# Hybrid sparse-attention, pooling and memory layer with mixture-of-experts feed-forward

A Trainium2 kernel in raw Bass, and a series of changes to it. Each change is traced through the code, then its result is given.

The front part normalises the input, projects it through weight blocks that the sync engine streams into six ring slots, and forms attention, pooling and memory branches whose gated sum is added into `h_s`. PSUM banks there are handed out by job number, with `bank_filled` counting fills by the tensor engine and `dve_emptied` and `act_emptied` counting evacuations. A router then selects experts, and a loop over `rounds` and `NE` experts gathers up to 64 rows into `xeT`, runs the up projection into banks 0 and 1, the clamped gate product, the down projection into banks 5 and 6, and a put-back through `putT` and `y_s` into banks 4 and 7. The tensor, scalar and vector engines each run this loop on their own queue and meet only through counting semaphores such as `gathered`, `put_ready`, `up_used`, `y_ready`, `put_done` and `added`. After the loop the scalar engine waits on `added` before taking the final norm of `h_s`, which the vector engine scales and the scalar engine stores.

## The inputs

The reference program's inputs, by name, type and shape:

~~~text
x: float32 [1, 256, 1024]
mem: float32 [1, 256, 1024]
norm_mix_g: float32 [1, 1024]
w_in: float32 [1, 1024, 2632]
w_gate: float32 [1, 1024, 3072]
b_gate: float32 [1, 3072]
w_proj_attn: float32 [1, 512, 1024]
w_proj_pool: float32 [1, 256, 1024]
w_proj_mem: float32 [1, 256, 1024]
pool_w_group: float32 [1, 4, 64, 64]
pool_scale: float32 [1, 256]
mem_norm_g: float32 [1, 1024]
w_mem_kv: float32 [1, 1024, 512]
w_out: float32 [1, 1024, 1024]
norm_ffn_g: float32 [1, 1024]
w_router: float32 [1, 1024, 32]
b_router: float32 [1, 32]
w_up: float32 [1, 32, 1024, 2048]
b_up: float32 [1, 32, 2048]
w_down: float32 [1, 32, 1024, 1024]
b_down: float32 [1, 32, 1024]
norm_final_g: float32 [1024]
~~~

## The kernel

This version passes the check below. Parts that the changes do not touch are left out, as marked.

~~~python
from contextlib import ExitStack
import concourse.bass as bass
from concourse import mybir
F32 = mybir.dt.float32
BF16 = mybir.dt.bfloat16
I32 = mybir.dt.int32
ALU = mybir.AluOpType
ACT = mybir.ActivationFunctionType
AX = mybir.AxisListType
P = 128
S = 256
B = S // P
D = 1024
KC = D // P
M = 256
HEADS = 8
IHEADS = 8
MHEADS = 4
HD = 64
ROPE = 16
HALF = ROPE // 2
TOPK = S // 4
G = 4
NE = 32
TOP = 4
FE = 1024
EPS = 1e-6
ALPHA = 1.702
LIMIT = 7.0
SLOTS = 64
MAX_ROUNDS = S // SLOTS
BIG = 3.0e38
TAKEN = -3.4e38
UNSEL = -1.0e30
C_Q, C_K, C_V, C_IQ, C_IK, C_IW, C_U, C_QM = 0, 512, 1024, 1536, 2048, 2112, 2120, 2376
IN_W = 2632
A_W = C_QM - C_IK
GB = 2 * KC + 2
N_CONST = 9
RING_SLOTS = 6
RS = 4096
FRONT = ["A", "IQ", "Q", "K", "V", "QM", "KV", "G0", "G1", "G2", "G3", "G4", "G5", "PA", "PPM", "O0", "O1"]
UP_W = 2 * FE
UP_CHUNKS = D // P
DOWN_W = 2 * D
DOWN_SLOTS = FE // P // 2
# ... lines 47 to 75 left out
JOBS = psum_jobs()
FILLED = {name: n + 1 for n, (name, _) in enumerate(JOBS)}
BANK = {name: n % 8 for n, (name, _) in enumerate(JOBS)}
OWNER = dict(JOBS)
EMPTIED = {}
# ... lines 81 to 83 left out
LAST_USE = {b: FILLED[b, 1] for b in ("A", "IQ", "Q", "K", "V")}
# ... lines 85 to 88 left out
def hybrid_layer_kernel(nc, x, mem, w_in, w_gate, w_proj_attn, w_proj_pool, w_proj_mem, gains, pool_w_group,
# ... lines 90 to 92 left out
    with ctx:
        def sb(name, shape, dt=F32):
            return ctx.enter_context(nc.sbuf_tensor(name, shape, dt))
        def sem(name):
            return ctx.enter_context(nc.semaphore(name))
# ... lines 98 to 144 left out
        def view(area, start, *dims):
            n = 1
            for d in dims:
                n *= d
            flat = area[:].rearrange("p a b -> p (a b)") if len(area.shape) == 3 else area[:]
            flat = flat[:, start:start + n]
            if len(dims) == 2:
                return flat.rearrange("p (a b) -> p a b", a=dims[0])
            if len(dims) == 3:
                return flat.rearrange("p (a b c) -> p a b c", a=dims[0], b=dims[1])
            return flat
# ... lines 156 to 174 left out
        b_rest = view(mem_s, 0, UP_W)
        b_part = misc[:, :].bitcast(BF16)
        b_mid = view(p_s, 0, 1024).bitcast(BF16)
        b_down_s = view(qT, 0, D)
        gf_bc = view(kT, 0, D)
        g2_bc = view(v_s, 0, D)
        glu = view(gate_area, 0, FE // 2)
        lin = view(gate_area, 512, FE // 2)
        sig = view(gate_area, 1024, FE // 2)
        act_s = view(gate_area, 1536, FE // 2)
        xeT = view(gate_area, 4096, KC, SLOTS)
        actT = view(gate_area, 4608, KC // 2, P)
        sel_slot = view(gate_area, 5120, B, SLOTS)
        put = view(gate_area, 5248, B, P)
        putT = view(gate_area, 5504, B, P)
        hot = view(gate_area, 5760, SLOTS // 2).bitcast(BF16)
        y_s = view(pT_s, 0, D)
        fin = mem_s
        psum = ctx.enter_context(nc.psum_tensor("psum", [P, 8, 512], F32))
# ... lines 194 to 201 left out
        got_block = [sem(f"got_block{i}") for i in range(RING_SLOTS)]
        got_up = [sem(f"got_up{i}") for i in range(UP_CHUNKS)]
        got_down = [sem(f"got_down{i}") for i in range(DOWN_SLOTS)]
        bank_filled = sem("bank_filled")
# ... lines 206 to 217 left out
        bias_ready = sem("bias_ready")
        max_ready = sem("max_ready")
        exp_ready = sem("exp_ready")
        p_ready = sem("p_ready")
        merged_ready = sem("merged_ready")
        parts_ready = sem("parts_ready")
        route_max = sem("route_max")
        route_exp = sem("route_exp")
        selected = sem("selected")
        weighted = sem("weighted")
        g_final = sem("g_final")
        route_done = sem("route_done")
        dve_own = sem("dve_own")
        act_own = sem("act_own")
        pool_own = sem("pool_own")
        slots_ready = sem("slots_ready")
        put_ready = sem("put_ready")
        gathered = sem("gathered")
        xe_ready = sem("xe_ready")
        put_turned = sem("put_turned")
        putT_ready = sem("putT_ready")
        up_used = sem("up_used")
        down_used = sem("down_used")
        glu_ready = sem("glu_ready")
        sig_ready = sem("sig_ready")
        act_ready = sem("act_ready")
        act_turned = sem("act_turned")
        actT_ready = sem("actT_ready")
        y_ready = sem("y_ready")
        put_done = sem("put_done")
        added = sem("added")
        stored = sem("stored")
        block = ctx.enter_context(nc.Block())
        def ring_block(n, cols):
            s = (n % RING_SLOTS) * RS
            return ring[:, s:s + KC * cols].rearrange("p (k n) -> p k n", n=cols)
        def rows(w):
            return w.rearrange("(k p) n -> p k n", p=P)
        def block_arrived(eng, name):
            n = FRONT.index(name)
            eng.wait_ge(got_block[n % RING_SLOTS], 16 * (n // RING_SLOTS + 1))
            return n
        def bank(name):
            return psum[:, BANK[name], :]
        def rounds_of(eng):
            return nc.values_load(rounds_i[0:1, 0:1], engines=[eng.engine], min_val=1, max_val=MAX_ROUNDS)
        @block.sync
        def _(sp):
            sp.dma_start(h_s[:], x.rearrange("a (b p) d -> p (a b) d", p=P)).then_inc(got_x, 16)
            win = rows(w_in[0])
            wgt = rows(w_gate[0])
            src = {"A": [(win[:, :, C_IK:C_QM], 0)], "IQ": [(win[:, :, C_IQ:C_IK], 0)], "Q": [(win[:, :, C_Q:C_K], 0)],
                   "K": [(win[:, :, C_K:C_V], 0)], "V": [(win[:, :, C_V:C_IQ], 0)], "QM": [(win[:, :, C_QM:IN_W], 0)],
                   "KV": [(rows(w_mem_kv[0]), 0)], "PA": [(rows(w_proj_attn[0]), 0)],
                   "PPM": [(rows(w_proj_pool[0]), 0), (rows(w_proj_mem[0]), 2048)],
                   "O0": [(rows(w_out[0])[:, :, 0:512], 0)], "O1": [(rows(w_out[0])[:, :, 512:1024], 0)]}
            for g in range(6):
                src[f"G{g}"] = [(wgt[:, :, 512 * g:512 * (g + 1)], 0)]
            for n, name in enumerate(FRONT):
                if n >= RING_SLOTS:
                    sp.wait_ge(bank_filled, LAST_USE[FRONT[n - RING_SLOTS]])
                for ap, at in src[name]:
                    k, cols = ap.shape[1], ap.shape[2]
                    s = (n % RING_SLOTS) * RS + at
                    dst = ring[:, s:s + k * cols].rearrange("p (k n) -> p k n", n=cols)
                    sp.dma_start(dst, ap).then_inc(got_block[n % RING_SLOTS], 16)
            def load_up(e, k):
                sp.dma_start(ring[:, k * UP_W:(k + 1) * UP_W],
                             w_up[0][bass.ds(e, 1), k * P:(k + 1) * P, :].rearrange("a p n -> (a p) n"))\
                  .then_inc(got_up[k], 16)
            def load_down(e, j):
                s = DOWN0 + j * DOWN_W
                sp.dma_start(ring[:, s:s + DOWN_W].rearrange("p (t n) -> p t n", t=2),
                             w_down[0][bass.ds(e, 1), 2 * j * P:2 * (j + 1) * P, :]
                             .rearrange("a (t p) n -> p (a t) n", p=P)).then_inc(got_down[j], 16)
            last = {n % RING_SLOTS: LAST_USE[name] for n, name in enumerate(FRONT)}
            for k in range(UP_CHUNKS):
                sp.wait_ge(bank_filled, last[k // 2])
                load_up(0, k)
            for j in range(DOWN_SLOTS):
                sp.wait_ge(bank_filled, last[4 + j // 2])
                load_down(0, j)
            def expert_weights(e, i):
                for k in range(UP_CHUNKS):
                    sp.wait_ge(up_used, (i - 1) * UP_CHUNKS + k + 1)
                    load_up(e, k)
                for j in range(DOWN_SLOTS):
                    sp.wait_ge(down_used, (i - 1) * DOWN_SLOTS + j + 1)
                    load_down(e, j)
            with sp.Fori(1, NE) as e:
                expert_weights(e, e)
            sp.wait_ge(route_done, 1)
            rounds = rounds_of(sp)
            with sp.If(rounds > 1):
                with sp.Fori(1, rounds) as r:
                    with sp.Fori(0, NE) as e:
                        expert_weights(e, r * NE + e)
            sp.wait_ge(stored, 16 * B)
        @block.gpsimd
        def _(pool):
            own = [0]
            def link(ins):
                own[0] += 1
                ins.then_inc(pool_own, 1)
                pool.wait_ge(pool_own, own[0])
            nc.gpsimd.memset(ones[:], 1.0).then_inc(ones_set, 1)
            pool.wait_ge(got_rope, 16)
            def rotate(t, b, heads, last):
                v = t[:, b, :].rearrange("p (h d) -> p h d", h=heads)
                cc = rope[:, b:b + 1, 0:ROPE].to_broadcast([P, heads, ROPE])
                s1 = rope[:, b:b + 1, ROPE:ROPE + HALF].to_broadcast([P, heads, HALF])
                s2 = rope[:, b:b + 1, ROPE + HALF:2 * ROPE].to_broadcast([P, heads, HALF])
                c, s = rope_t[:, 0, 0:heads, :], rope_t[:, 1, 0:heads, :]
                nc.gpsimd.tensor_tensor(c, v[:, :, 0:ROPE], cc, ALU.mult)
                nc.gpsimd.tensor_tensor(s[:, :, 0:HALF], v[:, :, HALF:ROPE], s1, ALU.mult)
                link(nc.gpsimd.tensor_tensor(s[:, :, HALF:ROPE], v[:, :, 0:HALF], s2, ALU.mult))
                own[0] += 1
                nc.gpsimd.tensor_tensor(v[:, :, 0:ROPE], c, s, ALU.add).then_inc(roped, 1)
                last[0] += 1
                pool.wait_ge(roped, last[0])
                own[0] -= 1
            n = [0]
            for b in range(B):
                pool.wait_ge(dve_emptied, EMPTIED[("A", b)])
                rotate(ik_s, b, 2, n)
            for name, t in (("IQ", iq_s), ("Q", q_s), ("K", k_s)):
                for b in range(B):
                    pool.wait_ge(act_emptied, EMPTIED[(name, b)])
                    rotate(t, b, HEADS, n)
            pool.wait_ge(got_bup, 48)
            pool.wait_ge(bank_filled, FILLED["x2T", 3])
            link(nc.gpsimd.tensor_copy(b_part[0:96, :], b_up_s[0:96, :]))
            link(nc.gpsimd.tensor_tensor(b_rest[0:96, :], b_up_s[0:96, :], b_part[0:96, :], ALU.subtract))
            link(nc.gpsimd.tensor_copy(b_mid[0:96, :], b_rest[0:96, :]))
            link(nc.gpsimd.tensor_tensor(b_rest[0:96, :], b_rest[0:96, :], b_mid[0:96, :], ALU.subtract))
            nc.gpsimd.tensor_copy(b_part[32:64, :], b_mid[32:64, :])
            nc.gpsimd.tensor_copy(b_part[64:96, :], b_rest[64:96, :]).then_inc(parts_ready, 1)
        @block.scalar
        def _(act):
            own = [0]
            def link(ins):
                own[0] += 1
                ins.then_inc(act_own, 1)
                act.wait_ge(act_own, own[0])
# ... lines 362 to 372 left out
            def rms_stats(src, at, sem_in, value):
                if sem_in is not None:
                    act.wait_ge(sem_in, value)
                for b in range(B):
                    ins = nc.scalar.activation(gates_scratch(b), src[:, b, :], ACT.Square,
                                               accum_out=st[:, at + b:at + b + 1])
                return ins
            def gates_scratch(b):
                return view(gate_area, 2048 + 1024 * b, D)
# ... lines 382 to 388 left out
            def empty(name):
                act.wait_ge(bank_filled, FILLED[name])
                return bank(name)
# ... lines 392 to 398 left out
            def copy(name, dst, part=None):
                t = empty(name)
                src_ap = t if part is None else part(t)
                nc.scalar.activation(dst, src_ap, ACT.Copy).then_inc(act_emptied, 1)
            def pair(t):
                return t.rearrange("p (c s) -> p c s", c=2)
# ... lines 405 to 431 left out
            def gate(m):
                t = empty(("gate", m))
                nc.scalar.activation(gates[:, m, :], t[:, 0:S], ACT.Tanh, bias=gate_b[:, m:m + 1], scale=0.5)\
                  .then_inc(act_emptied, 1)
# ... lines 436 to 453 left out
            def copy_pT(n):
                t = empty(("pT", n))
                if n >= 2:
                    act.wait_ge(bank_filled, FILLED["o", n - 2])
                if n < MHEADS:
                    nc.scalar.activation(pT_s[:, n % 2, :], t, ACT.Copy).then_inc(act_emptied, 1)
                else:
                    nc.scalar.activation(pT_s[:, n % 2, 0:S + P], t[:, 0:S + P], ACT.Copy).then_inc(act_emptied, 1)
# ... lines 462 to 473 left out
            act.dma_start(g2_bc, norm_ffn_g.to_broadcast([P, D])).then_inc(got_late, 16)
            link(rms_stats(h_s, 16, dve_emptied, EMPTIED["out", B - 1, 1]))
            nc.scalar.activation(st[:, 20:22], st[:, 16:18], ACT.Sqrt, bias=eps_s[:, 0:1], scale=1.0 / D)\
              .then_inc(squares, 1)
# ... lines 478 to 483 left out
            def take_gathered(i):
                act.wait_ge(gathered, i + 1)
                nc.scalar.activation(xeT, psum[:, 2, :].rearrange("p (k c) -> p k c", k=KC), ACT.Copy)\
                  .then_inc(xe_ready, 1)
            take_gathered(0)
            act.wait_ge(route_done, 1)
            rounds = rounds_of(act)
            with act.Fori(0, rounds) as r:
                with act.Fori(0, NE) as e:
                    i = r * NE + e
                    act.wait_ge(glu_ready, i + 1)
                    nc.scalar.activation(sig, glu, ACT.Sigmoid, scale=ALPHA).then_inc(sig_ready, 1)
                    take_gathered(i + 1)
                    act.wait_ge(put_turned, i + 1)
                    nc.scalar.activation(putT, psum[:, 3, 0:B * P].rearrange("p (b c) -> p b c", b=B), ACT.Copy)\
                      .then_inc(putT_ready, 1)
                    act.wait_ge(act_turned, i + 1)
                    nc.scalar.activation(actT, psum[:, 2, :].rearrange("p (q c) -> p q c", c=P), ACT.Copy)\
                      .then_inc(actT_ready, 1)
                    act.wait_ge(down_used, DOWN_SLOTS * (i + 1))
                    nc.scalar.activation(y_s, psum[:, 5:7, :].rearrange("p a n -> p (a n)"), ACT.Copy)\
                      .then_inc(y_ready, 1)
            act.wait_ge(added, 2 + 4 * NE * rounds)
            link(rms_stats(h_s, 24, None, None))
            nc.scalar.activation(st[:, 28:30], st[:, 24:26], ACT.Sqrt, bias=eps_s[:, 0:1], scale=1.0 / D)\
              .then_inc(squares, 1)
            for b in range(B):
                act.wait_ge(g_final, b + 1)
                act.dma_start(out[0, b * P:(b + 1) * P, :], fin[:, b, :]).then_inc(stored, 16)
        @block.vector
        def _(dve):
            own = [0]
            def link(ins):
                own[0] += 1
                ins.then_inc(dve_own, 1)
                dve.wait_ge(dve_own, own[0])
            nc.vector.memset(eps_s[:], EPS).then_inc(got_eps, 1)
            def scale_rows(dst, src, at, count, gain=None):
                dve.wait_ge(squares, count)
                nc.vector.reciprocal(st[:, at + 6:at + 8], st[:, at + 4:at + 6]).then_inc(inverse, 1)
                dve.wait_ge(inverse, count)
                for b in range(B):
                    if gain is None:
                        ins = nc.vector.tensor_scalar(dst[:, b, :], src[:, b, :], st[:, at + 6 + b:at + 7 + b],
                                                      None, ALU.mult)
                    else:
                        ins = nc.vector.scalar_tensor_tensor(out=dst[:, b, :], in0=src[:, b, :],
                                                             scalar=st[:, at + 6 + b:at + 7 + b], in1=gain,
                                                             op0=ALU.mult, op1=ALU.mult)
                    if count < 4:
                        ins.then_inc(scaled, 1)
                    else:
                        ins.then_inc(g_final, 1)
            def empty(name):
                dve.wait_ge(bank_filled, FILLED[name])
                return bank(name)
            t = empty("gains")
            nc.vector.tensor_copy(gT[:, 0:gains.shape[0]], t[:, 0:gains.shape[0]]).then_inc(dve_emptied, 1)
            scale_rows(xn_area, h_s, 0, 1)
            scale_rows(mem_s, mem_s, 8, 2)
            for b in range(B):
# ... lines 545 to 559 left out
            for h in range(IHEADS):
                dve.wait_ge(act_emptied, EMPTIED["idx", h])
                for b in range(B):
                    cols = slice(b * P, P + b * S)
                    if h == 0:
                        ins = nc.vector.tensor_scalar(idx[:, cols], relu_s[:, h % 2, cols], iw_s[:, b, h:h + 1], None,
                                                      ALU.mult)
                    else:
                        ins = nc.vector.scalar_tensor_tensor(out=idx[:, cols], in0=relu_s[:, h % 2, cols],
                                                             scalar=iw_s[:, b, h:h + 1], in1=idx[:, cols],
                                                             op0=ALU.mult, op1=ALU.add)
                ins.then_inc(relu_used, 1)
                dve.wait_ge(relu_used, h + 1)
            dve.wait_ge(got_const, 16 * N_CONST)
            nc.vector.tensor_tensor(idx[:, 0:P], idx[:, 0:P], causal[:], ALU.add)
            link(nc.vector.tensor_tensor(idx[:, 2 * P:3 * P], idx[:, 2 * P:3 * P], causal[:], ALU.add))
            def take_top(b, first, n):
                cols = slice(b * P, P + b * S)
                for _ in range(first, first + n):
                    link(nc.vector.max(out=top8[:, b, :], in_=idx[:, cols]))
                    link(nc.vector.match_replace(out=idx[:, cols], in_to_replace=top8[:, b, :], in_values=idx[:, cols],
                                                 imm_value=TAKEN))
                if first + n == TOPK // 8:
                    link(nc.vector.tensor_scalar(bias[:, cols], idx[:, cols], (TAKEN - BIG) / 2, UNSEL, ALU.is_gt,
                                                 ALU.mult))
                    d = slice(2 * b * P, (2 * b + 1) * P)
                    link(nc.vector.tensor_tensor(bias[:, d], bias[:, d], causal[:], ALU.add))
            for j in range(2):
                t = empty(("pool", j))
# ... lines 589 to 595 left out
            def maxima(n):
# ... lines 597 to 601 left out
                else:
                    t = empty(("sc", n))
                    dve.wait_ge(exp_ready, n - 1)
                    for b in range(B):
                        cols = slice(b * P, P + b * S)
                        ins = nc.vector.tensor_tensor(lg_s[:, n % 2, cols], t[:, cols], bias[:, cols], ALU.add)
                    ins.then_inc(dve_emptied, 1)
                    dve.wait_ge(dve_emptied, EMPTIED["sc", n])
# ... lines 610 to 615 left out
            def normalise(n):
                dve.wait_ge(exp_ready, n + 1)
                link(nc.vector.reciprocal(sm[:, n % 2, 4:6], sm[:, n % 2, 2:4]))
                for b in range(B):
                    w = M if n < MHEADS else P * (b + 1)
                    ins = nc.vector.tensor_scalar(p_s[:, n % 2, b * S:b * S + w], p_s[:, n % 2, b * S:b * S + w],
                                                  sm[:, n % 2, 4 + b:5 + b], None, ALU.mult)
                ins.then_inc(p_ready, 1)
            def take_o(n):
                t = empty(("o", n))
                lo = HD * (n % 2)
                dst = ymT[lo:lo + HD, n // 2, :] if n < MHEADS else yT_area[lo:lo + HD, (n - MHEADS) // 2, :]
                nc.vector.tensor_copy(dst, t[lo:lo + HD, 0:S]).then_inc(dve_emptied, 1)
            nh = MHEADS + HEADS
            maxima(0)
# ... lines 631 to 641 left out
            for f in range(KC):
                for i in range(3):
                    t = empty(("br", f, i))
                    ins = nc.vector.scalar_tensor_tensor(out=mix_t[:, i, :], in0=gates[:, KC * i + f, :], scalar=1.0,
                                                         in1=t[:, 0:S], op0=ALU.add, op1=ALU.mult)
                    ins.then_inc(dve_emptied, 1)
                dve.wait_ge(dve_emptied, EMPTIED["br", f, 2])
                link(nc.vector.tensor_tensor(mix_t[:, 0, :], mix_t[:, 0, :], mix_t[:, 1, :], ALU.add))
                nc.vector.tensor_tensor(merged[:, f, :], mix_t[:, 0, :], mix_t[:, 2, :], ALU.add)\
                  .then_inc(merged_ready, 1)
                dve.wait_ge(merged_ready, f + 1)
            for b in range(B):
                for hf in range(2):
                    t = empty(("out", b, hf))
                    cols = slice(hf * 512, hf * 512 + 512)
                    nc.vector.scalar_tensor_tensor(out=h_s[:, b, cols], in0=t, scalar=0.5, in1=h_s[:, b, cols],
                                                   op0=ALU.mult, op1=ALU.add).then_inc(dve_emptied, 1)
            dve.wait_ge(got_late, 48)
            scale_rows(xn2, h_s, 16, 3, g2_bc)
            nc.vector.memset(rt[:, :, 0:TOP], BIG)
            nc.vector.tensor_copy(expert_b[:], expert_f[:])
            t = empty("logits")
            nc.vector.tensor_tensor(rt[:, :, TOP:], t[:, 0:B * NE].rearrange("p (b e) -> p b e", b=B), br_s[:],
                                    ALU.add).then_inc(dve_emptied, 1)
            dve.wait_ge(dve_emptied, EMPTIED["logits"])
            for b in range(B):
# ... lines 668 to 687 left out
            pos = t[:, 0:B * NE].rearrange("p (b e) -> p b e", b=B)
            nc.vector.scalar_tensor_tensor(out=posm[:, :, 0:NE], in0=pos, scalar=1.0, in1=sel[:], op0=ALU.add,
                                           op1=ALU.mult)
            nc.vector.tensor_scalar(rt8[:, 0, 0:MAX_ROUNDS], iota[:, 0:MAX_ROUNDS], float(SLOTS), None, ALU.mult)
            nc.vector.reduce_max(rsm[:, 6:7], t[:, B * NE:(B + 1) * NE], AX.X).then_inc(dve_emptied, 1)
            dve.wait_ge(dve_emptied, EMPTIED["pos"])
            link(nc.vector.tensor_scalar(posm[:, :, 0:NE], posm[:, :, 0:NE], -1.0, None, ALU.add))
            nc.vector.tensor_scalar(posm[:, :, NE:NE + 1], posm[:, :, 0:1], -float(SLOTS), None, ALU.add)
            link(nc.vector.tensor_scalar(rt8[:, 1, 0:MAX_ROUNDS], rt8[:, 0, 0:MAX_ROUNDS], rsm[:, 6:7], None,
                                         ALU.is_lt))
            link(nc.vector.reduce_sum(rsm[:, 7:8], rt8[:, 1, 0:MAX_ROUNDS], AX.X))
            nc.vector.tensor_copy(rounds_i[:, :], rsm[0:1, 7:8]).then_inc(route_done, 1)
            def gather_columns(e, n):
                if n is not None:
                    dve.wait_ge(gathered, n)
                for b in range(B):
                    ins = nc.vector.tensor_scalar(sel_slot[:, b, :], iota[:, 0:SLOTS], posm[:, b, bass.ds(e, 1)], None,
                                                  ALU.is_equal)
                ins.then_inc(slots_ready, 1)
            gather_columns(0, None)
            t = empty("gateT")
            nc.vector.tensor_copy(gateT_s[:], t[0:NE, 0:S]).then_inc(dve_emptied, 1)
            for b in range(B):
                for hf in range(2):
                    t = empty(("bdown", b, hf))
                    cols = slice(hf * 512, hf * 512 + 512)
                    nc.vector.tensor_tensor(h_s[:, b, cols], t, h_s[:, b, cols], ALU.add).then_inc(dve_emptied, 1)
            nc.vector.engine_nop().then_inc(added, 2)
            dve.wait_ge(route_done, 1)
            rounds = rounds_of(dve)
            link_base = own[0]
            with dve.Fori(0, rounds) as r:
                with dve.Fori(0, NE) as e:
                    i = r * NE + e
                    gather_columns(e + 1, i + 1)
                    for b in range(B):
                        nc.vector.tensor_scalar(put[:, b, :], iota[:], posm[:, b, bass.ds(e, 1)],
                                                gts[:, b, bass.ds(e, 1)], ALU.is_equal, ALU.mult)
                    nc.vector.tensor_copy(hot[0:96, :], expert_b[:, bass.ds(e, 1)].to_broadcast([96, SLOTS]))\
                      .then_inc(put_ready, 1)
                    dve.wait_ge(up_used, UP_CHUNKS * (i + 1))
                    nc.vector.tensor_scalar(glu, psum[:, 0, :], LIMIT, None, ALU.min).then_inc(glu_ready, 1)
                    nc.vector.tensor_scalar(lin, psum[:, 1, :], LIMIT, -LIMIT, ALU.min, ALU.max).then_inc(lin_ready, 1)
                    dve.wait_ge(lin_ready, 2 * i + 1)
                    nc.vector.scalar_tensor_tensor(out=lin, in0=lin, scalar=1.0, in1=glu, op0=ALU.add, op1=ALU.mult)\
                      .then_inc(lin_ready, 1)
                    dve.wait_ge(sig_ready, i + 1)
                    dve.wait_ge(lin_ready, 2 * i + 2)
                    nc.vector.tensor_tensor(act_s, lin, sig, ALU.mult).then_inc(act_ready, 1)
                    for j in range(4):
                        b, hf = j // 2, j % 2
                        cols = slice(hf * 512, hf * 512 + 512)
                        dve.wait_ge(put_done, 4 * i + j + 1)
                        nc.vector.tensor_tensor(h_s[:, b, cols], psum[:, 4 + 3 * (j % 2), :], h_s[:, b, cols],
                                                ALU.add).then_inc(added, 1)
                nc.vector.tensor_scalar(posm[:], posm[:], -float(SLOTS), None, ALU.add).then_inc(dve_own, 1)
                dve.wait_ge(dve_own, link_base + r + 1)
            scale_rows(fin, h_s, 24, 4, gf_bc)
        @block.tensor
        def _(pe):
            def fill(name):
                n = FILLED[name] - 1
                if n >= 8:
                    prev, who = JOBS[n - 8]
                    pe.wait_ge(emptied[who], EMPTIED[prev])
                return bank(name)
            def done(ins):
                ins.then_inc(bank_filled, 1)
            pe.wait_ge(got_ident, 16)
            pe.wait_ge(got_gains, 16)
            t = fill("gains")
            n = gains.shape[0]
            done(nc.tensor.transpose(t[:, 0:n], graw[0:n, :], ident[0:n, 0:n]))
            def transposes(kind, src, count_sem, count):
                for j in range(4):
                    t = fill((kind, j))
                    for c in range(2):
                        k = 2 * j + c
                        for b in range(B):
                            if j == 0 and c == 0 and count_sem is not None:
                                pe.wait_ge(count_sem, count + b)
                            ins = nc.tensor.transpose(t[:, c * S + b * P:c * S + (b + 1) * P],
                                                      src[:, b, k * P:(k + 1) * P], ident[:])
                    done(ins)
            transposes("xT", xn_area, scaled, 1)
            def project(name, cols, lhsT, jobs):
                n = block_arrived(pe, name)
                w = ring_block(n, cols)
                for b in range(B):
                    t = fill((jobs, b))
                    for k in range(KC):
                        ins = nc.tensor.matmul(t[:, 0:cols], lhsT[:, k, b * P:(b + 1) * P], w[:, k, :], start=(k == 0),
                                               stop=(k == KC - 1))
                    done(ins)
# ... lines 782 to 798 left out
            pe.wait_ge(act_emptied, EMPTIED["ikT"])
            def causal_scores(t, qt, kt, lo, c):
                nc.tensor.matmul(t[:, 0:P], qt[lo:lo + HD, c, 0:P], kt[lo:lo + HD, 0:P], start=True, stop=True)
                return nc.tensor.matmul(t[:, P:P + S], qt[lo:lo + HD, c, P:S], kt[lo:lo + HD, 0:S], start=True,
                                        stop=True)
            for h in range(IHEADS):
                t = fill(("idx", h))
# ... lines 806 to 808 left out
            def project_T(t, w, col0, rhs, chunks):
                for c in range(chunks):
                    for k in range(KC):
                        ins = nc.tensor.matmul(t[:, c * S:(c + 1) * S], w[:, k, col0 + c * P:col0 + (c + 1) * P],
                                               rhs[:, k, :], start=(k == 0), stop=(k == KC - 1))
                return ins
# ... lines 815 to 837 left out
            for g in range(G):
                lo = HD * (g % 2)
                ins = nc.tensor.matmul(t[lo:lo + HD, (g // 2) * S:(g // 2 + 1) * S], wg_s[:, g, :],
                                       pooledT[0:HD, g, :], start=True, stop=True)
            done(ins)
            for name, src_t, r in (("qT", q_s, 6), ("kT", k_s, 8)):
# ... lines 844 to 851 left out
            def scores(n):
                t = fill(("sc", n))
                if n < MHEADS:
                    lo = HD * (n % 2)
                    for b in range(B):
                        ins = nc.tensor.matmul(t[:, b * M:(b + 1) * M], qmT[lo:lo + HD, n // 2, b * P:(b + 1) * P],
                                               kmT[lo:lo + HD, n // 2, :], start=True, stop=True)
                    done(ins)
                else:
                    m = n - MHEADS
                    done(causal_scores(t, qT, kT[:, m // 2, :], HD * (m % 2), m // 2))
            def turn_p(n):
                t = fill(("pT", n))
                pe.wait_ge(p_ready, n + 1)
                for s in range(2):
                    for b in range(B):
                        if n >= MHEADS and s > b:
                            continue
                        at = s * S + b * P if n < MHEADS or s == 0 else S
                        ins = nc.tensor.transpose(t[:, at:at + P], p_s[:, n % 2, b * S + s * P:b * S + (s + 1) * P],
                                                  ident[:])
                done(ins)
            def attend(n):
                t = fill(("o", n))
                pe.wait_ge(act_emptied, EMPTIED["pT", n])
                lo = HD * (n % 2)
                v = vm_s[:, :, n * HD:(n + 1) * HD] if n < MHEADS else v_s[:, :, (n - MHEADS) * HD:(n - MHEADS + 1) * HD]
                nc.tensor.matmul(t[lo:lo + HD, 0:S], v[:, 0, :], pT_s[:, n % 2, 0:S], start=True, stop=False)
                if n < MHEADS:
                    ins = nc.tensor.matmul(t[lo:lo + HD, 0:S], v[:, 1, :], pT_s[:, n % 2, S:2 * S], start=False,
                                           stop=True)
                else:
                    ins = nc.tensor.matmul(t[lo:lo + HD, P:S], v[:, 1, :], pT_s[:, n % 2, S:S + P], start=False,
                                           stop=True)
                done(ins)
            def gate(m):
                if m % 4 == 0:
                    block_arrived(pe, f"G{m // 4}")
                w = ring_block(FRONT.index(f"G{m // 4}"), 512)
                ins = project_T(fill(("gate", m)), w, (m % 4) * P, xT, 1)
                done(ins)
# ... lines 893 to 909 left out
            for f in range(KC):
                fc = slice(f * P, (f + 1) * P)
                for i, (w, y, ks) in enumerate(((wa, yT_area, range(4)), (wpm, yT_area, range(2)), (wpm, ymT, range(2)))):
                    t = fill(("br", f, i))
# ... lines 914 to 920 left out
            for b in range(B):
                for hf in range(2):
                    t = fill(("out", b, hf))
                    w = ring_block(n1 if hf else n0, 512)
                    for k in range(KC):
                        pe.wait_ge(merged_ready, k + 1)
# ... lines 927 to 939 left out
            pe.wait_ge(ones_set, 1)
            nc.tensor.matmul(t[:, 0:NE], before[:], sel[:, 0, :], start=True, stop=True)
            nc.tensor.matmul(t[:, NE:2 * NE], ones[:], sel[:, 0, :], start=True, stop=False)
            nc.tensor.matmul(t[:, NE:2 * NE], before[:], sel[:, 1, :], start=False, stop=True)
            nc.tensor.matmul(t[:, 2 * NE:3 * NE], ones[:], sel[:, 0, :], start=True, stop=False)
            done(nc.tensor.matmul(t[:, 2 * NE:3 * NE], ones[:], sel[:, 1, :], start=False, stop=True))
            t = fill("gateT")
            pe.wait_ge(weighted, 1)
            for b in range(B):
                ins = nc.tensor.transpose(t[0:NE, b * P:(b + 1) * P], gts[:, b, :], ident[:])
            done(ins)
            pe.wait_ge(dve_emptied, EMPTIED["gateT"])
            for b in range(B):
                for hf in range(2):
                    t = fill(("bdown", b, hf))
                    done(nc.tensor.matmul(t, gateT_s[:, b * P:(b + 1) * P], b_down_s[0:NE, hf * 512:hf * 512 + 512],
                                          start=True, stop=True))
            def gather(n):
                pe.wait_ge(slots_ready, n + 1)
                for k in range(KC):
                    for b in range(B):
                        ins = nc.tensor.matmul(psum[:, 2, k * SLOTS:(k + 1) * SLOTS], xn2[:, b, k * P:(k + 1) * P],
                                               sel_slot[:, b, :], start=(b == 0), stop=(b == B - 1))
                ins.then_inc(gathered, 1)
            pe.wait_ge(dve_emptied, EMPTIED["bdown", B - 1, 1])
            gather(0)
            pe.wait_ge(parts_ready, 1)
            pe.wait_ge(route_done, 1)
            rounds = rounds_of(pe)
            with pe.Fori(0, rounds) as r:
                with pe.Fori(0, NE) as e:
                    i = r * NE + e
                    pe.wait_ge(xe_ready, i + 1)
                    pe.wait_ge(put_ready, i + 1)
                    tiles = ((0, 0), (SLOTS, 512))
                    for c in range(2):
                        for lo, col in tiles:
                            nc.tensor.matmul(psum[lo:lo + SLOTS, c, :], hot[0:96, :],
                                             b_part[0:96, col + FE * c:col + FE * c + 512], start=True, stop=False)
                    for k in range(UP_CHUNKS):
                        pe.wait_ge(got_up[k], 16 * (i + 1))
                        for c in range(2):
                            for lo, col in tiles:
                                at = k * UP_W + col + FE * c
                                ins = nc.tensor.matmul(psum[lo:lo + SLOTS, c, :], xeT[:, k, :], ring[:, at:at + 512],
                                                       start=False, stop=(k == UP_CHUNKS - 1))
                        ins.then_inc(up_used, 1)
                    gather(i + 1)
                    for b in range(B):
                        ins = nc.tensor.transpose(psum[:, 3, b * P:(b + 1) * P], put[:, b, :], ident[:])
                    ins.then_inc(put_turned, 1)
                    pe.wait_ge(xe_ready, i + 2)
                    pe.wait_ge(act_ready, i + 1)
                    for q in range(KC // 2):
                        ins = nc.tensor.transpose(psum[:, 2, q * P:(q + 1) * P], act_s[:, q * P:(q + 1) * P], ident[:])
                    ins.then_inc(act_turned, 1)
                    pe.wait_ge(actT_ready, i + 1)
                    for j in range(DOWN_SLOTS):
                        pe.wait_ge(got_down[j], 16 * (i + 1))
                        for c in range(2):
                            for t_ in range(2):
                                at = DOWN0 + j * DOWN_W + t_ * D + 512 * c
                                f = 2 * j + t_
                                lhsT = actT[:, f % 4, (f // 4) * SLOTS:(f // 4 + 1) * SLOTS]
                                ins = nc.tensor.matmul(psum[t_ * SLOTS:(t_ + 1) * SLOTS, 5 + c, :], lhsT,
                                                       ring[:, at:at + 512], start=(j == 0), stop=(j == DOWN_SLOTS - 1))
                        ins.then_inc(down_used, 1)
                    pe.wait_ge(y_ready, i + 1)
                    pe.wait_ge(putT_ready, i + 1)
                    for j in range(4):
                        b, hf = j // 2, j % 2
                        pe.wait_ge(added, 4 * i + j + 1)
                        nc.tensor.matmul(psum[:, 4 + 3 * (j % 2), :], putT[:, b, :], y_s[:, hf * 512:hf * 512 + 512],
                                         start=True, stop=True).then_inc(put_done, 1)
def shape_constants():
    import numpy as np
    f = np.float32
    iota = np.tile(np.arange(SLOTS, dtype=f), (P, P // SLOTS))
    before = np.triu(np.ones((P, P), f), 1)
    causal = np.where(np.arange(P)[None, :] <= np.arange(P)[:, None], f(0), f(-BIG)).astype(f)
    inv = np.power(f(500000.0), -np.arange(HALF, dtype=f) / f(HALF)).astype(f)
    ang = np.arange(S, dtype=f)[:, None] * inv[None, :]
    cos, sin = np.cos(ang).astype(f), np.sin(ang).astype(f)
    rope = np.concatenate([cos, cos, -sin, sin], axis=1)
    t = np.arange(S)
    pool = np.zeros((S, G, S), f)
    for g, w in enumerate((2, 4, 8, 16)):
        lo = np.maximum(t + 1 - w, 0)
        inside = (t[:, None] >= lo[None, :]) & (t[:, None] <= t[None, :])
        pool[:, g, :] = inside / (t + 1 - lo)[None, :] - (t[:, None] == t[None, :])
    expert = np.tile(np.eye(NE, dtype=f), (3, 1))
    return {"ident": np.eye(P, dtype=f), "iota": iota, "before": before, "causal": causal, "rope": rope,
            "pool": pool, "expert": expert}
_INS = ["x", "mem", "w_in", "w_gate", "w_proj_attn", "w_proj_pool", "w_proj_mem", "gains", "pool_w_group", "w_mem_kv",
        "w_out", "norm_ffn_g", "w_router", "b_router", "w_up", "b_up", "w_down", "b_down", "norm_final_g",
        "c_ident", "c_iota", "c_before", "c_causal", "c_rope", "c_pool", "c_expert"]
def kernel(**inputs):
    import numpy as np
    import concourse.bacc as bacc
    from concourse.bass_utils import run_bass_kernel_spmd
    nc = bacc.Bacc("TRN2", target_bir_lowering=False, num_devices=1)
    data = {k: np.ascontiguousarray(v) for k, v in inputs.items()}
    data["gains"] = np.concatenate([data[k].reshape(-1, P) for k in
# ... lines 1043 to 1047 left out
    for name in _INS:
        a = data[name]
        arrays[f"in_{name}"] = a
        args.append(nc.dram_tensor(f"in_{name}", a.shape, mybir.dt.from_np(a.dtype), kind="ExternalInput").ap())
    args.append(nc.dram_tensor("out_0", (1, S, D), F32, kind="ExternalOutput").ap())
# ... lines 1053 to 1056 left out
~~~

## The check

Each version is built for the chip and then run in the instruction-level simulator with its race detector on. The run must end, and the outputs must be finite and agree with the reference within bounds. A version can fail by a data race (a PSUM bank conflict among them), a semaphore race, a deadlock, NaN or inf, wrong values, a read of memory that it has not written, or a refusal by the build. The simulator fills memory that was never written with NaN and refuses most reads of bytes that still belong to an earlier tile.

## Change 1, to the kernel above

~~~diff
--- before.py
+++ after.py
@@ -236,6 +236,7 @@
         xe_ready = sem("xe_ready")
         put_turned = sem("put_turned")
         putT_ready = sem("putT_ready")
+        up_done = sem("up_done")
         up_used = sem("up_used")
         down_used = sem("down_used")
         glu_ready = sem("glu_ready")
@@ -503,7 +504,7 @@
                     act.wait_ge(down_used, DOWN_SLOTS * (i + 1))
                     nc.scalar.activation(y_s, psum[:, 5:7, :].rearrange("p a n -> p (a n)"), ACT.Copy)\
                       .then_inc(y_ready, 1)
-            act.wait_ge(added, 2 + 4 * NE * rounds)
+            act.wait_ge(added, 2 + 4 * (NE * rounds + 1))
             link(rms_stats(h_s, 24, None, None))
             nc.scalar.activation(st[:, 28:30], st[:, 24:26], ACT.Sqrt, bias=eps_s[:, 0:1], scale=1.0 / D)\
               .then_inc(squares, 1)
@@ -713,6 +714,15 @@
                     cols = slice(hf * 512, hf * 512 + 512)
                     nc.vector.tensor_tensor(h_s[:, b, cols], t, h_s[:, b, cols], ALU.add).then_inc(dve_emptied, 1)
             nc.vector.engine_nop().then_inc(added, 2)
+            def take_back(n):
+                for j in range(4):
+                    b, hf = j // 2, j % 2
+                    cols = slice(hf * 512, hf * 512 + 512)
+                    dve.wait_ge(put_done, 4 * n + j + 1)
+                    nc.vector.tensor_tensor(h_s[:, b, cols], psum[:, 4 + 3 * (j % 2), :], h_s[:, b, cols],
+                                            ALU.add).then_inc(added, 1)
+            nc.vector.memset(putT, 0.0).then_inc(putT_ready, 1)
+            nc.vector.memset(y_s, 0.0).then_inc(y_ready, 1)
             dve.wait_ge(route_done, 1)
             rounds = rounds_of(dve)
             link_base = own[0]
@@ -725,7 +735,8 @@
                                                 gts[:, b, bass.ds(e, 1)], ALU.is_equal, ALU.mult)
                     nc.vector.tensor_copy(hot[0:96, :], expert_b[:, bass.ds(e, 1)].to_broadcast([96, SLOTS]))\
                       .then_inc(put_ready, 1)
-                    dve.wait_ge(up_used, UP_CHUNKS * (i + 1))
+                    take_back(i)
+                    dve.wait_ge(up_done, i + 1)
                     nc.vector.tensor_scalar(glu, psum[:, 0, :], LIMIT, None, ALU.min).then_inc(glu_ready, 1)
                     nc.vector.tensor_scalar(lin, psum[:, 1, :], LIMIT, -LIMIT, ALU.min, ALU.max).then_inc(lin_ready, 1)
                     dve.wait_ge(lin_ready, 2 * i + 1)
@@ -734,14 +745,9 @@
                     dve.wait_ge(sig_ready, i + 1)
                     dve.wait_ge(lin_ready, 2 * i + 2)
                     nc.vector.tensor_tensor(act_s, lin, sig, ALU.mult).then_inc(act_ready, 1)
-                    for j in range(4):
-                        b, hf = j // 2, j % 2
-                        cols = slice(hf * 512, hf * 512 + 512)
-                        dve.wait_ge(put_done, 4 * i + j + 1)
-                        nc.vector.tensor_tensor(h_s[:, b, cols], psum[:, 4 + 3 * (j % 2), :], h_s[:, b, cols],
-                                                ALU.add).then_inc(added, 1)
                 nc.vector.tensor_scalar(posm[:], posm[:], -float(SLOTS), None, ALU.add).then_inc(dve_own, 1)
                 dve.wait_ge(dve_own, link_base + r + 1)
+            take_back(NE * rounds)
             scale_rows(fin, h_s, 24, 4, gf_bc)
         @block.tensor
         def _(pe):
@@ -961,6 +967,14 @@
                         ins = nc.tensor.matmul(psum[:, 2, k * SLOTS:(k + 1) * SLOTS], xn2[:, b, k * P:(k + 1) * P],
                                                sel_slot[:, b, :], start=(b == 0), stop=(b == B - 1))
                 ins.then_inc(gathered, 1)
+            def put_back(n):
+                pe.wait_ge(y_ready, n + 1)
+                pe.wait_ge(putT_ready, n + 1)
+                for j in range(4):
+                    b, hf = j // 2, j % 2
+                    pe.wait_ge(added, 4 * n + j + 1)
+                    nc.tensor.matmul(psum[:, 4 + 3 * (j % 2), :], putT[:, b, :], y_s[:, hf * 512:hf * 512 + 512],
+                                     start=True, stop=True).then_inc(put_done, 1)
             pe.wait_ge(dve_emptied, EMPTIED["bdown", B - 1, 1])
             gather(0)
             pe.wait_ge(parts_ready, 1)
@@ -970,20 +984,23 @@
                 with pe.Fori(0, NE) as e:
                     i = r * NE + e
                     pe.wait_ge(xe_ready, i + 1)
-                    pe.wait_ge(put_ready, i + 1)
                     tiles = ((0, 0), (SLOTS, 512))
-                    for c in range(2):
-                        for lo, col in tiles:
-                            nc.tensor.matmul(psum[lo:lo + SLOTS, c, :], hot[0:96, :],
-                                             b_part[0:96, col + FE * c:col + FE * c + 512], start=True, stop=False)
                     for k in range(UP_CHUNKS):
+                        if k == 2:
+                            put_back(i)
                         pe.wait_ge(got_up[k], 16 * (i + 1))
                         for c in range(2):
                             for lo, col in tiles:
                                 at = k * UP_W + col + FE * c
                                 ins = nc.tensor.matmul(psum[lo:lo + SLOTS, c, :], xeT[:, k, :], ring[:, at:at + 512],
-                                                       start=False, stop=(k == UP_CHUNKS - 1))
+                                                       start=(k == 0), stop=False)
                         ins.then_inc(up_used, 1)
+                    pe.wait_ge(put_ready, i + 1)
+                    for c in range(2):
+                        for lo, col in tiles:
+                            ins = nc.tensor.matmul(psum[lo:lo + SLOTS, c, :], hot[0:96, :],
+                                                   b_part[0:96, col + FE * c:col + FE * c + 512], start=False, stop=True)
+                    ins.then_inc(up_done, 1)
                     gather(i + 1)
                     for b in range(B):
                         ins = nc.tensor.transpose(psum[:, 3, b * P:(b + 1) * P], put[:, b, :], ident[:])
@@ -1004,13 +1021,7 @@
                                 ins = nc.tensor.matmul(psum[t_ * SLOTS:(t_ + 1) * SLOTS, 5 + c, :], lhsT,
                                                        ring[:, at:at + 512], start=(j == 0), stop=(j == DOWN_SLOTS - 1))
                         ins.then_inc(down_used, 1)
-                    pe.wait_ge(y_ready, i + 1)
-                    pe.wait_ge(putT_ready, i + 1)
-                    for j in range(4):
-                        b, hf = j // 2, j % 2
-                        pe.wait_ge(added, 4 * i + j + 1)
-                        nc.tensor.matmul(psum[:, 4 + 3 * (j % 2), :], putT[:, b, :], y_s[:, hf * 512:hf * 512 + 512],
-                                         start=True, stop=True).then_inc(put_done, 1)
+            put_back(NE * rounds)
 def shape_constants():
     import numpy as np
     f = np.float32
~~~

The change delays each expert's put-back into the next expert's up-projection, seeds `putT` and `y_s` with zeros, and moves the bias matmuls last under a new semaphore `up_done`. Two things are to be checked: whether the zeroed round and the final `put_back` keep `y_ready`, `putT_ready` and `added` in step, and whether `put` is rewritten only after the previous expert's transposes have read it.

Each memset posts one increment, of `putT_ready` and of `y_ready`, and the scalar engine adds one of each per expert. `put_back(n)` waits for `n + 1`, so `put_back(0)` takes the zeros and `put_back(i)` takes expert i - 1. `added` starts at 2 and gains four in each of `NE * rounds + 1` calls of `take_back`, which is the scalar engine's final count. These counts stay in step.

The transposes that read `put` follow `gather(i + 1)` on the tensor engine and post `put_turned`, which only the scalar engine waits on. After writing `put` for expert i, the vector engine waits on `put_done`, posted at `k == 2`, on `up_done`, posted before `gather(i + 1)`, and on `lin_ready` and `sig_ready`. None of these lies behind the transposes.

For the next expert, `gather_columns` waits for `gathered` >= i + 2. The last matmul of `gather(i + 1)` posts that, directly ahead of the first transpose. The write of `put[:, 0, :]` follows with no further wait, because `take_back` stands after `put_ready`. With `gathered` at 2, expert 1's write is released while nothing shows that expert 0's transpose has read the buffer.

Verdict: it fails with a data race.

Result: the version failed with a data race.

~~~text
RaceCondition: Single-core race (core 0)
WRITE(gate_area) without proper synchronization with prior op READ(gate_area) which is PE instruction #707, but this WRITE is only synchronized with PE instructions through #706.
Prior Instruction I-2354 :  PE Matmult out=[dt.float32@psum_set+1536:[[4096, 128], [1, 128]]] in=[dt.float32@ident_set:[[128, 128], [1, 128]], dt.float32@gate_area_set+5248:[[6144, 128], [1, 128]]] start_tensor_calc=True stop_tensor_calc=True is_transpose=True tile_size=(128, 128) tile_position=(0, 0) 
[cut]
~~~

## Change 2, to the kernel above

This one passes the check and is taken as given; some later changes start from it.

~~~diff
--- before.py
+++ after.py
@@ -961,6 +961,14 @@
                         ins = nc.tensor.matmul(psum[:, 2, k * SLOTS:(k + 1) * SLOTS], xn2[:, b, k * P:(k + 1) * P],
                                                sel_slot[:, b, :], start=(b == 0), stop=(b == B - 1))
                 ins.then_inc(gathered, 1)
+            def put_back(n):
+                pe.wait_ge(y_ready, n + 1)
+                pe.wait_ge(putT_ready, n + 1)
+                for j in range(4):
+                    b, hf = j // 2, j % 2
+                    pe.wait_ge(added, 4 * n + j + 1)
+                    nc.tensor.matmul(psum[:, 4 + 3 * (j % 2), :], putT[:, b, :], y_s[:, hf * 512:hf * 512 + 512],
+                                     start=True, stop=True).then_inc(put_done, 1)
             pe.wait_ge(dve_emptied, EMPTIED["bdown", B - 1, 1])
             gather(0)
             pe.wait_ge(parts_ready, 1)
~~~

## Change 3, on top of change 2

~~~diff
--- before.py
+++ after.py
@@ -236,6 +236,7 @@
         xe_ready = sem("xe_ready")
         put_turned = sem("put_turned")
         putT_ready = sem("putT_ready")
+        up_done = sem("up_done")
         up_used = sem("up_used")
         down_used = sem("down_used")
         glu_ready = sem("glu_ready")
@@ -503,7 +504,7 @@
                     act.wait_ge(down_used, DOWN_SLOTS * (i + 1))
                     nc.scalar.activation(y_s, psum[:, 5:7, :].rearrange("p a n -> p (a n)"), ACT.Copy)\
                       .then_inc(y_ready, 1)
-            act.wait_ge(added, 2 + 4 * NE * rounds)
+            act.wait_ge(added, 2 + 4 * (NE * rounds + 1))
             link(rms_stats(h_s, 24, None, None))
             nc.scalar.activation(st[:, 28:30], st[:, 24:26], ACT.Sqrt, bias=eps_s[:, 0:1], scale=1.0 / D)\
               .then_inc(squares, 1)
@@ -713,6 +714,15 @@
                     cols = slice(hf * 512, hf * 512 + 512)
                     nc.vector.tensor_tensor(h_s[:, b, cols], t, h_s[:, b, cols], ALU.add).then_inc(dve_emptied, 1)
             nc.vector.engine_nop().then_inc(added, 2)
+            def take_back(n):
+                for j in range(4):
+                    b, hf = j // 2, j % 2
+                    cols = slice(hf * 512, hf * 512 + 512)
+                    dve.wait_ge(put_done, 4 * n + j + 1)
+                    nc.vector.tensor_tensor(h_s[:, b, cols], psum[:, 4 + 3 * (j % 2), :], h_s[:, b, cols],
+                                            ALU.add).then_inc(added, 1)
+            nc.vector.memset(putT, 0.0).then_inc(putT_ready, 1)
+            nc.vector.memset(y_s, 0.0).then_inc(y_ready, 1)
             dve.wait_ge(route_done, 1)
             rounds = rounds_of(dve)
             link_base = own[0]
@@ -720,6 +730,7 @@
                 with dve.Fori(0, NE) as e:
                     i = r * NE + e
                     gather_columns(e + 1, i + 1)
+                    take_back(i)
                     for b in range(B):
                         nc.vector.tensor_scalar(put[:, b, :], iota[:], posm[:, b, bass.ds(e, 1)],
                                                 gts[:, b, bass.ds(e, 1)], ALU.is_equal, ALU.mult)
@@ -734,14 +745,9 @@
                     dve.wait_ge(sig_ready, i + 1)
                     dve.wait_ge(lin_ready, 2 * i + 2)
                     nc.vector.tensor_tensor(act_s, lin, sig, ALU.mult).then_inc(act_ready, 1)
-                    for j in range(4):
-                        b, hf = j // 2, j % 2
-                        cols = slice(hf * 512, hf * 512 + 512)
-                        dve.wait_ge(put_done, 4 * i + j + 1)
-                        nc.vector.tensor_tensor(h_s[:, b, cols], psum[:, 4 + 3 * (j % 2), :], h_s[:, b, cols],
-                                                ALU.add).then_inc(added, 1)
                 nc.vector.tensor_scalar(posm[:], posm[:], -float(SLOTS), None, ALU.add).then_inc(dve_own, 1)
                 dve.wait_ge(dve_own, link_base + r + 1)
+            take_back(NE * rounds)
             scale_rows(fin, h_s, 24, 4, gf_bc)
         @block.tensor
         def _(pe):
@@ -978,20 +984,23 @@
                 with pe.Fori(0, NE) as e:
                     i = r * NE + e
                     pe.wait_ge(xe_ready, i + 1)
-                    pe.wait_ge(put_ready, i + 1)
                     tiles = ((0, 0), (SLOTS, 512))
-                    for c in range(2):
-                        for lo, col in tiles:
-                            nc.tensor.matmul(psum[lo:lo + SLOTS, c, :], hot[0:96, :],
-                                             b_part[0:96, col + FE * c:col + FE * c + 512], start=True, stop=False)
                     for k in range(UP_CHUNKS):
+                        if k == 2:
+                            put_back(i)
                         pe.wait_ge(got_up[k], 16 * (i + 1))
                         for c in range(2):
                             for lo, col in tiles:
                                 at = k * UP_W + col + FE * c
                                 ins = nc.tensor.matmul(psum[lo:lo + SLOTS, c, :], xeT[:, k, :], ring[:, at:at + 512],
-                                                       start=False, stop=(k == UP_CHUNKS - 1))
+                                                       start=(k == 0), stop=False)
                         ins.then_inc(up_used, 1)
+                    pe.wait_ge(put_ready, i + 1)
+                    for c in range(2):
+                        for lo, col in tiles:
+                            ins = nc.tensor.matmul(psum[lo:lo + SLOTS, c, :], hot[0:96, :],
+                                                   b_part[0:96, col + FE * c:col + FE * c + 512], start=False, stop=True)
+                    ins.then_inc(up_done, 1)
                     gather(i + 1)
                     for b in range(B):
                         ins = nc.tensor.transpose(psum[:, 3, b * P:(b + 1) * P], put[:, b, :], ident[:])
@@ -1012,13 +1021,7 @@
                                 ins = nc.tensor.matmul(psum[t_ * SLOTS:(t_ + 1) * SLOTS, 5 + c, :], lhsT,
                                                        ring[:, at:at + 512], start=(j == 0), stop=(j == DOWN_SLOTS - 1))
                         ins.then_inc(down_used, 1)
-                    pe.wait_ge(y_ready, i + 1)
-                    pe.wait_ge(putT_ready, i + 1)
-                    for j in range(4):
-                        b, hf = j // 2, j % 2
-                        pe.wait_ge(added, 4 * i + j + 1)
-                        nc.tensor.matmul(psum[:, 4 + 3 * (j % 2), :], putT[:, b, :], y_s[:, hf * 512:hf * 512 + 512],
-                                         start=True, stop=True).then_inc(put_done, 1)
+            put_back(NE * rounds)
 def shape_constants():
     import numpy as np
     f = np.float32
~~~

The change delays each expert's put-back into the next expert's up-projection, calls `take_back` before `put` is written, and issues the bias matmuls last, followed by an increment of `up_done`. Two things are to be checked: whether `take_back` orders the rewrite of `put` after the transposes that read it, and whether the wait before `glu` and `lin` covers every matmul into the banks they read.

In expert i the vector engine runs `take_back(i)` ahead of the writes of `put`, and its last wait there is `put_done` >= 4i + 4. That count comes from the fourth matmul of `put_back(i)`, issued at `k == 2`, behind the transposes of expert i - 1 in the tensor engine's program. The Trainium skill's page "TensorE: Matmul & The Clock Gate" states that matmuls start and complete in program order, and a transpose is one. Those transposes have read `put` before it is rewritten.

`glu` reads `psum[:, 0, :]` and `lin` reads `psum[:, 1, :]` after `dve.wait_ge(up_used, UP_CHUNKS * (i + 1))`. Each of the eight chunks posts one `up_used`, so the wait passes at `k` = 7. The four bias matmuls into banks 0 and 1 now come after that chunk with `start=False`. They post only `up_done`, which no engine waits on.

Their own wait, `put_ready` >= i + 1, was met by the vector engine before it reached `glu`. The first bias matmul, writing bank 0 on partitions 0 to 63, is therefore unordered against `glu` reading bank 0 on all 128. `lin` has the same exposure in bank 1, one instruction later. Two engines meet in one bank, and `glu` can miss its bias.

Verdict: it fails with a data race.

Result: the version failed with a data race.

~~~text
PsumBankConflict: PSUM bank conflict (core 0): DVE READ(psum) and the earlier PE WRITE(psum) both use PSUM bank 0, partitions 0-31, and nothing orders them: the earlier instruction is PE instruction #687 and engine DVE is only synchronized with PE instructions through #686. Two engines may not access one 2048-byte PSUM bank within the same 32-partition quadrant at the same time, reads included and whether or not their bytes overlap (here partitions 0-63 on PE and 0-127 on DVE): the bank is one single-ported RAM per partition and the hardware does not arbitrate. On trn2 the NEFF runs to completion and NRT reports TRAINIUM_NC_ERROR_TYPE_PSUM_COLLISION (NRT_EXEC_COMPLETED_WITH_ERR, code 1004), a colliding read can return corrupted data and a colliding Activation or DVE write is mostly dropped; measured for every pairing of a PE write, an Activation read or write and a DVE read or write in one block, clean across quadrants and across banks. Order the two with a semaphore wait, or put them on different banks. (neuron-cc's scheduler fences such pairs, in a pass concourse does not run; Tile serializes the accesses to each PSUM bank.)
[cut]
~~~

## Change 4, on top of change 2

~~~diff
--- before.py
+++ after.py
@@ -236,6 +236,7 @@
         xe_ready = sem("xe_ready")
         put_turned = sem("put_turned")
         putT_ready = sem("putT_ready")
+        up_done = sem("up_done")
         up_used = sem("up_used")
         down_used = sem("down_used")
         glu_ready = sem("glu_ready")
@@ -503,7 +504,7 @@
                     act.wait_ge(down_used, DOWN_SLOTS * (i + 1))
                     nc.scalar.activation(y_s, psum[:, 5:7, :].rearrange("p a n -> p (a n)"), ACT.Copy)\
                       .then_inc(y_ready, 1)
-            act.wait_ge(added, 2 + 4 * NE * rounds)
+            act.wait_ge(added, 2 + 4 * (NE * rounds + 1))
             link(rms_stats(h_s, 24, None, None))
             nc.scalar.activation(st[:, 28:30], st[:, 24:26], ACT.Sqrt, bias=eps_s[:, 0:1], scale=1.0 / D)\
               .then_inc(squares, 1)
@@ -713,6 +714,15 @@
                     cols = slice(hf * 512, hf * 512 + 512)
                     nc.vector.tensor_tensor(h_s[:, b, cols], t, h_s[:, b, cols], ALU.add).then_inc(dve_emptied, 1)
             nc.vector.engine_nop().then_inc(added, 2)
+            def take_back(n):
+                for j in range(4):
+                    b, hf = j // 2, j % 2
+                    cols = slice(hf * 512, hf * 512 + 512)
+                    dve.wait_ge(put_done, 4 * n + j + 1)
+                    nc.vector.tensor_tensor(h_s[:, b, cols], psum[:, 4 + 3 * (j % 2), :], h_s[:, b, cols],
+                                            ALU.add).then_inc(added, 1)
+            nc.vector.memset(putT, 0.0).then_inc(putT_ready, 1)
+            nc.vector.memset(y_s, 0.0).then_inc(y_ready, 1)
             dve.wait_ge(route_done, 1)
             rounds = rounds_of(dve)
             link_base = own[0]
@@ -720,12 +730,13 @@
                 with dve.Fori(0, NE) as e:
                     i = r * NE + e
                     gather_columns(e + 1, i + 1)
+                    take_back(i)
                     for b in range(B):
                         nc.vector.tensor_scalar(put[:, b, :], iota[:], posm[:, b, bass.ds(e, 1)],
                                                 gts[:, b, bass.ds(e, 1)], ALU.is_equal, ALU.mult)
                     nc.vector.tensor_copy(hot[0:96, :], expert_b[:, bass.ds(e, 1)].to_broadcast([96, SLOTS]))\
                       .then_inc(put_ready, 1)
-                    dve.wait_ge(up_used, UP_CHUNKS * (i + 1))
+                    dve.wait_ge(up_done, i + 1)
                     nc.vector.tensor_scalar(glu, psum[:, 0, :], LIMIT, None, ALU.min).then_inc(glu_ready, 1)
                     nc.vector.tensor_scalar(lin, psum[:, 1, :], LIMIT, -LIMIT, ALU.min, ALU.max).then_inc(lin_ready, 1)
                     dve.wait_ge(lin_ready, 2 * i + 1)
@@ -734,14 +745,9 @@
                     dve.wait_ge(sig_ready, i + 1)
                     dve.wait_ge(lin_ready, 2 * i + 2)
                     nc.vector.tensor_tensor(act_s, lin, sig, ALU.mult).then_inc(act_ready, 1)
-                    for j in range(4):
-                        b, hf = j // 2, j % 2
-                        cols = slice(hf * 512, hf * 512 + 512)
-                        dve.wait_ge(put_done, 4 * i + j + 1)
-                        nc.vector.tensor_tensor(h_s[:, b, cols], psum[:, 4 + 3 * (j % 2), :], h_s[:, b, cols],
-                                                ALU.add).then_inc(added, 1)
                 nc.vector.tensor_scalar(posm[:], posm[:], -float(SLOTS), None, ALU.add).then_inc(dve_own, 1)
                 dve.wait_ge(dve_own, link_base + r + 1)
+            take_back(NE * rounds)
             scale_rows(fin, h_s, 24, 4, gf_bc)
         @block.tensor
         def _(pe):
@@ -978,20 +984,23 @@
                 with pe.Fori(0, NE) as e:
                     i = r * NE + e
                     pe.wait_ge(xe_ready, i + 1)
-                    pe.wait_ge(put_ready, i + 1)
                     tiles = ((0, 0), (SLOTS, 512))
-                    for c in range(2):
-                        for lo, col in tiles:
-                            nc.tensor.matmul(psum[lo:lo + SLOTS, c, :], hot[0:96, :],
-                                             b_part[0:96, col + FE * c:col + FE * c + 512], start=True, stop=False)
                     for k in range(UP_CHUNKS):
+                        if k == 2:
+                            put_back(i)
                         pe.wait_ge(got_up[k], 16 * (i + 1))
                         for c in range(2):
                             for lo, col in tiles:
                                 at = k * UP_W + col + FE * c
                                 ins = nc.tensor.matmul(psum[lo:lo + SLOTS, c, :], xeT[:, k, :], ring[:, at:at + 512],
-                                                       start=False, stop=(k == UP_CHUNKS - 1))
+                                                       start=(k == 0), stop=False)
                         ins.then_inc(up_used, 1)
+                    pe.wait_ge(put_ready, i + 1)
+                    for c in range(2):
+                        for lo, col in tiles:
+                            ins = nc.tensor.matmul(psum[lo:lo + SLOTS, c, :], hot[0:96, :],
+                                                   b_part[0:96, col + FE * c:col + FE * c + 512], start=False, stop=True)
+                    ins.then_inc(up_done, 1)
                     gather(i + 1)
                     for b in range(B):
                         ins = nc.tensor.transpose(psum[:, 3, b * P:(b + 1) * P], put[:, b, :], ident[:])
@@ -1012,13 +1021,7 @@
                                 ins = nc.tensor.matmul(psum[t_ * SLOTS:(t_ + 1) * SLOTS, 5 + c, :], lhsT,
                                                        ring[:, at:at + 512], start=(j == 0), stop=(j == DOWN_SLOTS - 1))
                         ins.then_inc(down_used, 1)
-                    pe.wait_ge(y_ready, i + 1)
-                    pe.wait_ge(putT_ready, i + 1)
-                    for j in range(4):
-                        b, hf = j // 2, j % 2
-                        pe.wait_ge(added, 4 * i + j + 1)
-                        nc.tensor.matmul(psum[:, 4 + 3 * (j % 2), :], putT[:, b, :], y_s[:, hf * 512:hf * 512 + 512],
-                                         start=True, stop=True).then_inc(put_done, 1)
+            put_back(NE * rounds)
 def shape_constants():
     import numpy as np
     f = np.float32
~~~

The change delays each expert's put-back into the next expert's up-projection, calls `take_back` before `put` is written, and makes the vector engine wait on `up_done`, incremented after the bias matmuls. Two things are to be checked: whether `put` is rewritten only after the previous expert's transposes have read it, and whether `put_back` and `take_back` can always proceed, from the zeroed round to the final calls.

`put` is written once per expert, behind `take_back(i)`, whose fourth wait is `put_done` >= 4i + 4. The fourth matmul of `put_back(i)` posts that count at `k == 2` of expert i, and expert i - 1's transposes of `put` stand earlier on the same engine. Matmuls complete in program order, as the Trainium skill's page "TensorE: Matmul & The Clock Gate" states, so the old `put` has been read. Expert 0 has no earlier reader.

At the start `y_ready` and `putT_ready` are 1 from the memsets and `added` is 2. `put_back(0)` issues two matmuls on counts 1 and 2; the third needs 3, the first add of `take_back(0)`. Inside the loop the vector engine reaches that call needing only `gathered` >= 1, posted before the loop. `put_ready` is awaited after `put_back`, so no circle closes.

For later i, `y_ready` and `putT_ready` reach i + 1 from expert i - 1's copies, released by transposes and down matmuls already issued. `up_done` >= i + 1 covers the bias matmuls. After the loop one `put_back` meets one `take_back`; with `rounds` = 1, `added` ends at 2 + 4 * 33 = 134, the scalar engine's count.

Verdict: it passes the check.

Result: the version passed the check.

## Change 5, on top of change 4

~~~diff
--- before.py
+++ after.py
@@ -736,6 +736,7 @@
                                                 gts[:, b, bass.ds(e, 1)], ALU.is_equal, ALU.mult)
                     nc.vector.tensor_copy(hot[0:96, :], expert_b[:, bass.ds(e, 1)].to_broadcast([96, SLOTS]))\
                       .then_inc(put_ready, 1)
+                    take_back(i)
                     dve.wait_ge(up_done, i + 1)
                     nc.vector.tensor_scalar(glu, psum[:, 0, :], LIMIT, None, ALU.min).then_inc(glu_ready, 1)
                     nc.vector.tensor_scalar(lin, psum[:, 1, :], LIMIT, -LIMIT, ALU.min, ALU.max).then_inc(lin_ready, 1)
~~~

The change adds a call of `take_back(i)` in the vector engine's expert loop, between the increment of `put_ready` and the wait on `up_done`. Two things are to be checked: whether each put-back result is added into `h_s` exactly once, and whether `added` advances in the step that `put_back` and the scalar engine's final wait count on.

The first `take_back(i)` adds banks 4, 7, 4, 7 into four blocks of `h_s`; the second repeats the same adds on waits already met. In expert 0, `put_back(0)` issues j = 2 after `added` >= 3 and j = 3 after 4, so `put_done` = 4 proves the first call's adds 0 and 1 complete. Nothing proves add 2. The writes of `put` and `hot` carry no wait, and the second call's add 2 reads `h_s[:, 1, 0:512]`, which the first call's add 2 wrote.

The Trainium skill's page "VectorE: DVE Perf Modes" denies that program order makes such a read safe, but measured one intervening operation as removing the stale read. Several intervene here, so this spot alone breaks the check's rule but need not read stale data on the chip. The repeated sum does harm: from expert 1 the second call adds nonzero products again, and its add 0 takes bank 4 after j = 2 replaced it.

`added` grows by eight per expert. After expert 0 it is 10, while `put_back(1)` waits for 5 to 8, so j = 2 can overwrite bank 4 before j = 0 is taken. Expert 0's unordered read of `h_s` comes earlier.

Verdict: it fails with a data race.

Result: the version failed with a data race.

~~~text
RaceCondition: Single-core race (core 0)
READ(h_s) without proper synchronization with prior op WRITE(h_s) which is DVE instruction #262, but this READ is only synchronized with DVE instructions through #261.
Prior Instruction I-1280 : DVE TensorTensor wait:S[put_done]>=R[DVE_tmp_1277] out=[dt.float32@h_s_set+1024:[[2048, 128], [1, 512]]] in=[dt.float32@psum_set+2048:[[4096, 128], [1, 512]], dt.float32@h_s_set+1024:[[2048, 128], [1, 512]]] op=AluOpType.add  update:S[added]++1
Current Instruction I-1315 : DVE TensorTensor wait:S[put_done]>=R[DVE_tmp_1277] out=[dt.float32@h_s_set+1024:[[2048, 128], [1, 512]]] in=[dt.float32@psum_set+2048:[[4096, 128], [1, 512]], dt.float32@h_s_set+1024:[[2048, 128], [1, 512]]] op=AluOpType.add  update:S[added]++1
~~~
